# Head widened from one to two rows per partition, with two transposes woven into one interleaved store tile

A Trainium2 kernel in Tile, reviewed for correctness before it was run.

## The reference

~~~python
import numpy as np
def setup_inputs():
    batch, seq, dim = 32, 512, 1024
    return {
        "x": np.random.randn(batch, seq, dim).astype(np.float32),
        "multiplier": 0.5,
    }
def reference(x: np.ndarray, multiplier: float) -> np.ndarray:
    return (np.sum(x, axis=-1) * multiplier).astype(np.float32)
import numpy as _np_drawn
_drawn = setup_inputs
def setup_inputs():
    _np_drawn.random.seed(59236596)
    return _drawn()
~~~

## The kernel before

This version passed the check below.

~~~python
from contextlib import ExitStack
import concourse.bass as bass
import concourse.tile as tile
from concourse import mybir
from concourse._compat import with_exitstack
@with_exitstack
def tile_sum_mul_kernel(
    ctx: ExitStack,
    tc: tile.TileContext,
    x: bass.AP,
    multiplier: float,
    out: bass.AP,
):
    nc = tc.nc
    tc.close()
    tc.compile()
    nc.switch_body("work")
    P = nc.NUM_PARTITIONS
    fp32 = mybir.dt.float32
    ADD = mybir.AluOpType.add
    x_flat = x.flatten_outer_dims()
    N, D = x_flat.shape
    rows = N // P
    out_flat = out.rearrange("b s -> (b s)")
    mul = float(multiplier)
    B = 16
    n_blocks = rows // B
    assert N == P * rows and rows == n_blocks * B
    Q = 32
    sizes = [B - 1] + [B] * (n_blocks - 2)
    own = 1 + sum(sizes)
    x_rows = x_flat[P : P * own, :].rearrange("(p c) d -> p c d", p=P)
    x_last = x_flat[P * own : N, :].rearrange("(p c) d -> p c d", p=P)
    out_head = out_flat[0:P].rearrange("(q c) -> q c", c=Q)
    out_rows = out_flat[P : P * own].rearrange("(p c) -> p c", p=P)
    out_last = out_flat[P * own : N].rearrange("(p c) -> p c", p=P)
    def sbuf(name, *shape):
        return ctx.enter_context(nc.sbuf_tensor(name, list(shape), fp32)).ap()
    bufs = 3
    buf = [sbuf(f"xb{i}", P, B, D) for i in range(bufs)]
    sums = sbuf("sums", P, rows)
    res = sbuf("res", P, rows)
    head = sbuf("head", P, 1, D)
    column = sbuf("column", P, Q)
    row = sbuf("row", P, Q)
    cuts = [384, 736, D]
    at = 368
    end = sbuf("end", P, at + D - cuts[1])
    def sem(name):
        return nc.alloc_semaphore(name=name)
    dve_done = sem("dve_done")
    act_done = sem("act_done")
    counts = {"dve": 0, "act": 0}
    def marks(i, engine):
        s = dve_done if engine == "dve" else act_done
        i.then_inc(s, 1)
        counts[engine] += 1
        return counts[engine]
    def load(name, dst, src, free=None, behind=None):
        landed = sem(name)
        i = nc.sync.dma_start(out=dst, in_=src)
        if free is not None:
            i.wait_op(dve_done, free, "sem-ge")
        if behind is not None:
            i.wait_op(behind, 16, "sem-ge")
        i.then_inc(landed, 16)
        return landed
    def act_row(t, r, dst):
        return nc.scalar.activation(
            out=t[:, r, :],
            in_=t[:, r, :],
            func=mybir.ActivationFunctionType.Copy,
            scale=mul,
            accum_out=dst,
        )
    def dve_sum(row, dst, scale):
        mid = row.shape[-1] // 2
        return nc.vector.tensor_tensor_reduce(
            out=row[:, 0:mid],
            in0=row[:, 0:mid],
            in1=row[:, mid:],
            scale=scale,
            scalar=0.0,
            op0=ADD,
            op1=ADD,
            accum_out=dst,
        )
    landed_head = load("landed_head", head[:, 0, :], x_flat[0:P, :])
    cleared = marks(nc.vector.memset(column, 0.0), "dve")
    nc.scalar.wait_ge(landed_head, 16)
    nc.scalar.wait_ge(dve_done, cleared)
    summed = marks(act_row(head, 0, column[:, 0:1]), "act")
    turned = nc.vector.transpose(out=row, in_=column)
    turned.wait_op(act_done, summed, "sem-ge")
    marks(turned, "dve")
    freed = []
    blocks = []
    for b, n in enumerate(sizes):
        c0 = 1 + sum(sizes[:b])
        t = buf[b % bufs][:, 0:n, :]
        landed = load(
            f"landed{b}",
            t,
            x_rows[:, c0 - 1 : c0 - 1 + n, :],
            freed[b - bufs] if b >= bufs else None,
        )
        blocks.append(landed)
        h = n if b < n_blocks - 2 else n // 2
        nc.vector.wait_ge(landed, 16)
        done = marks(
            nc.vector.reduce_sum(
                out=sums[:, c0 : c0 + h], in_=t[:, 0:h, :], axis=mybir.AxisListType.X
            ),
            "dve",
        )
        freed.append(done)
        scaled = nc.vector.tensor_single_scalar(
            out=res[:, c0 : c0 + h],
            in_=sums[:, c0 : c0 + h],
            scalar=mul,
            op=mybir.AluOpType.mult,
        )
        scaled.wait_op(dve_done, done, "sem-ge")
        early_dve = marks(scaled, "dve")
        if h < n:
            nc.scalar.wait_ge(landed, 16)
            for r in range(h, n):
                i = act_row(t, r, res[:, c0 + r : c0 + r + 1])
            early_act = marks(i, "act")
    c0 = own
    t = buf[(n_blocks - 1) % bufs]
    nc.sync.wait_ge(dve_done, freed[n_blocks - 1 - bufs])
    flat = t.rearrange("p c d -> p (c d)")
    flat_last = x_last.rearrange("p c d -> p (c d)")
    bounds = [0, 10 * D, 14 * D, 15 * D + cuts[0]]
    landed = [
        load(f"landed_p{k}", flat[:, lo:hi], flat_last[:, lo:hi], free, behind)
        for k, (lo, hi, free, behind) in enumerate(
            zip(
                bounds[:-1],
                bounds[1:],
                (None, None, freed[n_blocks - 3]),
                (None, blocks[n_blocks - 3], None),
            )
        )
    ]
    landed_end = [
        load(f"landed_e{k}", end[:, to : to + hi - lo], x_last[:, B - 1, lo:hi], free, behind)
        for k, (to, lo, hi, free, behind) in enumerate(
            (
                (0, cuts[0], cuts[1], None, blocks[n_blocks - 2]),
                (at, cuts[1], D, freed[n_blocks - 2], None),
            )
        )
    ]
    nc.sync.wait_ge(dve_done, early_dve)
    early = nc.sync.dma_start(out=out_rows, in_=res[:, 1:own])
    early.wait_op(act_done, early_act, "sem-ge")
    early_stored = sem("early_stored")
    early.then_inc(early_stored, 16)
    first = nc.sync.dma_start(out=out_head, in_=row[0:P:Q, :])
    first_stored = sem("first_stored")
    first.then_inc(first_stored, 16)
    summed_up = sem("summed_up")
    on_act = {1, 4, 7, 9, 13, 14}
    for k, (lo, hi) in enumerate(((0, 10), (10, 14), (14, 15))):
        on = [r for r in range(lo, hi) if r in on_act]
        nc.scalar.wait_ge(landed[k], 16)
        for r in on:
            i = act_row(t, r, res[:, c0 + r : c0 + r + 1])
        if k == len(landed) - 1:
            i.then_inc(summed_up, 1)
        on = [r for r in range(lo, hi) if r not in on_act]
        nc.vector.wait_ge(landed[k], 16)
        for r in on:
            dve_sum(t[:, r, :], res[:, c0 + r : c0 + r + 1], mul)
    dve_sum(t[:, B - 1, 0 : cuts[0]], end[:, at - 2 : at - 1], 1.0)
    nc.vector.wait_ge(landed_end[0], 16)
    second = dve_sum(end[:, 0 : cuts[1] - cuts[0]], end[:, at - 1 : at], 1.0)
    second.then_inc(landed_end[1], 1)
    final = dve_sum(end[:, at - 2 :], res[:, rows - 1 : rows], mul)
    final.wait_op(landed_end[1], 17, "sem-ge")
    final.then_inc(summed_up, 1)
    store = nc.sync.dma_start(out=out_last, in_=res[:, own:])
    store.wait_op(summed_up, 2, "sem-ge")
    stored = sem("stored")
    store.then_inc(stored, 16)
    nc.sync.wait_ge(early_stored, 16)
    nc.sync.wait_ge(first_stored, 16)
    nc.sync.drain()
    nc.sync.wait_ge(stored, 16)
    def start_loads_at_entry(nc_):
        entry, *rest = nc_.main_func.blocks
        is_sp = lambda i: i.engine == mybir.EngineType.SP
        is_load = lambda i: type(i).__name__ == "InstDMACopy"
        for block in rest:
            body = list(block.instructions)
            own = [i for i in body if is_sp(i)]
            if not any(is_load(i) for i in own):
                continue
            lead = []
            for i in own:
                if not is_load(i) or i.sync_info.on_wait:
                    break
                lead.append(i)
            names = {i.name for i in lead}
            block.instructions = [i for i in body if i.name not in names]
            head = list(entry.instructions)
            at = next(
                k for k, i in enumerate(head) if is_sp(i) and type(i).__name__ == "InstDrain"
            )
            entry.instructions = head[:at] + lead + head[at:]
            return
    nc.at_finalize(start_loads_at_entry)
_INS = ['x', 'multiplier']
_OUTS = [((32, 512), 'float32')]
_NUMBERS = {'multiplier': 0.5}
def kernel(**inputs):
    import numpy as _np
    import concourse.bacc as _bacc
    import concourse.tile as _tile
    from concourse import mybir as _mybir
    from concourse.bass_utils import run_bass_kernel_spmd as _run
    nc = _bacc.Bacc("TRN2", target_bir_lowering=False, num_devices=1)
    arrays, args = {}, []
    for name in _INS:
        if name in _NUMBERS:
            args.append(_NUMBERS[name])
            continue
        a = _np.ascontiguousarray(inputs[name])
        if a.dtype.kind in "iu":
            a = a.astype(_np.int64)
        arrays[f"in_{name}_dram"] = a
        args.append(nc.dram_tensor(f"in_{name}_dram", a.shape, _mybir.dt.from_np(a.dtype), kind="ExternalInput").ap())
    for i, (shape, dtype) in enumerate(_OUTS):
        dt = _mybir.dt.from_np(_np.dtype(dtype))
        args.append(nc.dram_tensor(f"out_{i}_dram", shape, dt, kind="ExternalOutput").ap())
    with _tile.TileContext(nc) as tc:
        tile_sum_mul_kernel(tc, *args)
    r = _run(nc, [arrays], core_ids=[0])
    got = tuple(r.results[0][f"out_{i}_dram"] for i in range(len(_OUTS)))
    return got[0]
~~~

## The change

The kernel sums each row of `x` and scales it, with a short head section loaded first so that compute can start early. This version gives the head `H = 2` rows per partition, so the first full block shrinks to 14 rows. Each head row is summed on ScalarE into its own zeroed column tile and turned by a 32×32 VectorE transpose. The two turned tiles are then copied into alternate elements of `row`, so that four partitions each store 64 consecutive outputs.

~~~diff
--- before.py
+++ after.py
@@ -26,24 +26,27 @@
     B = 16
     n_blocks = rows // B
     assert N == P * rows and rows == n_blocks * B
     Q = 32
-    sizes = [B - 1] + [B] * (n_blocks - 2)
-    own = 1 + sum(sizes)
-    x_rows = x_flat[P : P * own, :].rearrange("(p c) d -> p c d", p=P)
+    H = 2
+    sizes = [B - H] + [B] * (n_blocks - 2)
+    own = H + sum(sizes)
+    x_head = x_flat[0 : P * H, :].rearrange("(p c) d -> p c d", p=P)
+    x_rows = x_flat[P * H : P * own, :].rearrange("(p c) d -> p c d", p=P)
     x_last = x_flat[P * own : N, :].rearrange("(p c) d -> p c d", p=P)
-    out_head = out_flat[0:P].rearrange("(q c) -> q c", c=Q)
-    out_rows = out_flat[P : P * own].rearrange("(p c) -> p c", p=P)
+    out_head = out_flat[0 : P * H].rearrange("(q c) -> q c", c=Q * H)
+    out_rows = out_flat[P * H : P * own].rearrange("(p c) -> p c", p=P)
     out_last = out_flat[P * own : N].rearrange("(p c) -> p c", p=P)
     def sbuf(name, *shape):
         return ctx.enter_context(nc.sbuf_tensor(name, list(shape), fp32)).ap()
     bufs = 3
     buf = [sbuf(f"xb{i}", P, B, D) for i in range(bufs)]
     sums = sbuf("sums", P, rows)
     res = sbuf("res", P, rows)
-    head = sbuf("head", P, 1, D)
-    column = sbuf("column", P, Q)
-    row = sbuf("row", P, Q)
+    head = sbuf("head", P, H, D)
+    columns = [sbuf(f"column{j}", P, Q) for j in range(H)]
+    turns = [sbuf(f"turn{j}", P, Q) for j in range(H)]
+    row = sbuf("row", P, Q, H)
     cuts = [384, 736, D]
     at = 368
     end = sbuf("end", P, at + D - cuts[1])
     def sem(name):
@@ -84,25 +87,31 @@
             op0=ADD,
             op1=ADD,
             accum_out=dst,
         )
-    landed_head = load("landed_head", head[:, 0, :], x_flat[0:P, :])
-    cleared = marks(nc.vector.memset(column, 0.0), "dve")
+    landed_head = load("landed_head", head, x_head)
+    for column in columns:
+        cleared = marks(nc.vector.memset(column, 0.0), "dve")
     nc.scalar.wait_ge(landed_head, 16)
     nc.scalar.wait_ge(dve_done, cleared)
-    summed = marks(act_row(head, 0, column[:, 0:1]), "act")
-    turned = nc.vector.transpose(out=row, in_=column)
-    turned.wait_op(act_done, summed, "sem-ge")
-    marks(turned, "dve")
+    for j, column in enumerate(columns):
+        summed = marks(act_row(head, j, column[:, 0:1]), "act")
+    nc.vector.wait_ge(act_done, summed)
+    for column, turn in zip(columns, turns):
+        turned = marks(nc.vector.transpose(out=turn, in_=column), "dve")
+    for j, turn in enumerate(turns):
+        woven = nc.vector.tensor_copy(out=row[:, :, j], in_=turn)
+        woven.wait_op(dve_done, turned, "sem-ge")
+        marks(woven, "dve")
     freed = []
     blocks = []
     for b, n in enumerate(sizes):
-        c0 = 1 + sum(sizes[:b])
+        c0 = H + sum(sizes[:b])
         t = buf[b % bufs][:, 0:n, :]
         landed = load(
             f"landed{b}",
             t,
-            x_rows[:, c0 - 1 : c0 - 1 + n, :],
+            x_rows[:, c0 - H : c0 - H + n, :],
             freed[b - bufs] if b >= bufs else None,
         )
         blocks.append(landed)
         h = n if b < n_blocks - 2 else n // 2
@@ -153,13 +162,13 @@
             )
         )
     ]
     nc.sync.wait_ge(dve_done, early_dve)
-    early = nc.sync.dma_start(out=out_rows, in_=res[:, 1:own])
+    early = nc.sync.dma_start(out=out_rows, in_=res[:, H:own])
     early.wait_op(act_done, early_act, "sem-ge")
     early_stored = sem("early_stored")
     early.then_inc(early_stored, 16)
-    first = nc.sync.dma_start(out=out_head, in_=row[0:P:Q, :])
+    first = nc.sync.dma_start(out=out_head, in_=row[0:P:Q].rearrange("q i j -> q (i j)"))
     first_stored = sem("first_stored")
     first.then_inc(first_stored, 16)
     summed_up = sem("summed_up")
     on_act = {1, 4, 7, 9, 13, 14}
~~~

## The check

The check is the build for the chip, then a run in the instruction-level simulator with its race detector on. The run must end, and the outputs must be finite and agree with the reference within bounds. The ways it can end:

A. it passes
B. a data race: two accesses to the same memory (SBUF, PSUM or DRAM) that nothing orders
C. a semaphore race: a wait that different increments can meet, or an increment or clear that is not ordered with a wait and can change what the wait sees
D. deadlock or hang: instructions wait on each other for ever, whether the build finds the cycle, the simulator stops, or the run times out
E. NaN or inf turns up in an output or on the way
F. wrong values: finite, but they differ from the reference by more than the check allows
G. a read of memory that was never written or still holds another tile's data, or an access out of bounds
H. the build refuses the kernel: no space, an operand or instruction that the hardware rules do not allow, or a check of the builder such as low-precision accumulation
I. the chip stops the program with an error

## The review, before the run

**Indices.** Here `rows = 128`, `n_blocks = 8` and `sizes = [14, 16×6]`, so `own = 2 + 14 + 96 = 112`, and the last 16 rows still fill columns 112 to 127. `x_head` maps `head[p, c]` to row `2p + c`. `x_rows` has `c = 110`. Its slice `c0 - H : c0 - H + n` starts at 0 for block 0 and at 14 for block 1, and block 6 ends at 110. `out_rows` is `[128, 110]` and matches `res[:, H:own]`.

**Head layout.** After the transpose, `turn_j[32q, i] = column_j[32q + i, 0]`, which is output `2(32q + i) + j = 64q + 2i + j`. The copy puts it at `row[32q, i, j]`. `row[0:P:Q].rearrange("q i j -> q (i j)")` places it at position `2i + j` of partition `32q`. `out_head` has `c = Q * H = 64`, so the destination is `64q + 2i + j`, which agrees. The merge is contiguous because `j` has step 1 and `i` has step 2.

**`dve_done`.** Only VectorE increments it. The memsets give 1 and 2, the transposes 3 and 4, and the woven copies 5 and 6. Block 0's reduce is 7. `cleared` is 2, so ScalarE waits for both memsets. `turned` is 4, so each copy waits for both transposes through `woven.wait_op(dve_done, turned, "sem-ge")`. Later thresholds come from the same counter and shift with it.

**`act_done`.** Only ScalarE increments it. The head rows give 1 and 2. The last row of block 6 gives 3, which is `early_act`. `nc.vector.wait_ge(act_done, summed)` waits for 2 and stands before both transposes. It orders the accumulator writes and, through ScalarE's own wait, the memsets. VectorE waits for ScalarE only after issuing both memsets, so there is no cycle.

**`head`.** One DMA writes both rows, and `nc.scalar.wait_ge(landed_head, 16)` precedes both activations. Each activation works in place on its own row and has its own accumulator column. No later load reuses this tensor.

**`row`.** It is written by copies 5 and 6 and read by the `first` DMA. SP has already passed `nc.sync.wait_ge(dve_done, early_dve)`, a much higher count, so the store is ordered.

**Uninitialised reads.** The transposes read all 32 columns, which are zeroed apart from column 0, which is then written by the accumulator. All of `turn` and of `row` is written before it is read.

**SBUF space.** Three blocks take 196608 bytes per partition. `head` takes 8192, `sums` and `res` 1024, the columns, turns and `row` 768, and `end` 2624. The total is 209216 bytes. The Trainium skill's page "SBUF — State Buffer" gives about 208 KiB usable, or 212992 bytes, so roughly 3.7 KB remain.

**Entry hoist.** The head load and blocks 0 to 2 still carry no wait. Block 3 still waits for `freed[0]`, so the moved prefix is the same set of loads.

**Tail.** Buffer choice, bounds, `summed_up` and `landed_end` are untouched. `c0 = own = 112` is unchanged in value.

**Hardware rules.** The copy's output is fp32 with an element step of 2, its partitions come from dim 0, and its shape `[128, 32]` equals that of `turn`. The partition-strided source of the `first` DMA was already used before.

**Numerics.** The head still sums `0.5 * x` in fp32, so nothing of note changes.

**Least trusted place.** The two woven copies write interleaved words of one tile with no wait between them. The byte sets are disjoint: `j = 0` takes even words and `j = 1` takes odd words. Both run on the same in-order engine. Only a detector that compares bounding ranges and also ignores engine order would object. The remaining worry is the narrower SBUF margin, and the arithmetic closes it.

Chances: A 87%, B 4%, C 1%, D 1%, E 1%, F 2%, G 1%, H 3%, I 0%.

Forecast: A

## The result

The version passed the check. It also gave the right result on a Trainium2 chip.

## Which parts matter

Each of these was run through the same check:

- the change without its part at lines 157 to 161 (from `early = nc.sync.dma_start(out=out_rows, in_=res[:, 1:own])`) of the kernel before: was refused by the build ("AssertionError: in_.size() = 14208, out.size() = 14080 in_.shape = (128, 111), out.shape = (128, 110) /   line 248, in kernel: tile_sum_mul_kernel(tc, *args) /   line 166, in tile_sum_mul_kernel: early = nc.sync.dma_start(out=out_rows, in_=res[:, 1:own])")

## Why

**The pass shows that this version holds. Which lines are needed is mostly argued from the code.** Only one run with a part left out is shown.

**Row split.** With `H = 2`, `sizes` is 14 followed by six 16s, so `own = 2 + 14 + 96 = 112`. Every user of the old offset 1 has to move with `H`, among them `x_rows`, `c0`, `x_rows[:, c0 - H : c0 - H + n, :]`, `out_rows` and `res[:, H:own]`.

The run that put back lines 157 to 161 decides the last of these. It paired `res[:, 1:own]`, shape `(128, 111)`, with an output of `(128, 110)`, and the build refused it: 14208 elements against 14080. Those lines also hold the `first` store. The build stopped at `early`, so that run says nothing about the rearranged `first` source.

**Head layout.** `x_head` places row `2p + c` at `head[p, c]`. After its transpose, `turn_j[32q, i]` is output `64q + 2i + j`. The line `nc.vector.tensor_copy(out=row[:, :, j], in_=turn)` puts it at offset `2i + j`, and `out_head` has 64 elements per row. Laying out the two turns one after the other would give finite values in the wrong order (not run).

**Transposes to copies.** Only VectorE raises `dve_done`: memsets to 2, transposes to 4, copies to 6. Both copies carry `woven.wait_op(dve_done, turned, "sem-ge")` with `turned = 4`, a count that needs both transposes complete. A wait for 3 would not cover the second transpose (not run). The Trainium skill's "VectorE: DVE Perf Modes" page reports stale reads between two consecutive VectorE instructions with no semaphore between them. It adds that one VectorE instruction in between also removed them, and here one stands between each transpose and its copy.

**ScalarE to the transposes.** `nc.vector.wait_ge(act_done, summed)` waits for 2, after both head rows, and stands before both transposes. A wait for 1 would leave the second column's sum unordered with its transpose (not run). ScalarE first waits for `cleared = 2`, so both memsets come before the accumulator writes. VectorE issues both memsets before it waits, so no cycle forms.

**Copies to the store.** SP passes `nc.sync.wait_ge(dve_done, early_dve)` before `first`. Seven blocks of two increments follow the count of 6, so `early_dve` is 20 and both copies are covered.

**Interleaved writes.** The copies write even and odd words of `row` with no wait between them. The byte sets are disjoint, and the race detector raised nothing.

**Space.** The tensors total 209216 bytes per partition, and the build accepted them.

**What is not settled.** No run removes one of the new waits, so no run shows that any of them is needed. No earlier try is shown.

## On a chip

A simulator pass leaves open how the same-engine handoff from transpose to copy behaves on silicon; the VectorE page named above reports stale reads for two consecutive instructions without a wait, and this code has the wait as well as one other instruction in between. The result states that the version also gave the right values on a Trainium2 chip. How often it was run there is not shown.

## The review in hindsight

The forecast was A at 87%, and it was right. Two steps decided it. The first followed an output through the head: `row[32q, i, j]` and the destination both came to `64q + 2i + j`. The second counted `dve_done` from 1 to 6 and showed that `turned` is 4, so each copy waits for both transposes.

The check that "`out_rows` is `[128, 110]` and matches `res[:, H:own]`" is the one the left-out run bears on directly: the old slice gave 111 columns and the build refused it.

The least trusted place, the two interleaved copies, was closed by disjoint byte sets, and the run agreed. No real flaw shows. The review could have said why the copies carry a semaphore wait at all on an in-order engine, since it leaned on that same engine order when it discussed the interleaved writes.

## What to carry to other kernels

When a constant offset becomes a parameter, list every slice that carried the old value and compare element counts on both sides of each DMA; here one store left behind was refused by the build. That kind of check sees only sizes, so an interleaved layout still has to be followed from input row to output index by hand. Where one VectorE instruction reads what an earlier one wrote, look for a semaphore wait whose count covers every producer.
